# A change to a kernel

A Trainium2 kernel in Tile. Each change is traced through the code before it is run; then its result is given, and at the end why.

## The inputs

From the reference program:

~~~python
D_MODEL = 2048
BATCH = 1
SEQ = 512
DEPTH = 1
HEAD_DIM = 128
D_MIX = D_MODEL
FOX_HEADS = 8
NSA_HEADS = 8
NSA_KV_HEADS = 2
NSA_GROUP = NSA_HEADS // NSA_KV_HEADS
CMP_LEN = 32
CMP_STRIDE = 16
CMP_HIDDEN = 2 * HEAD_DIM
SLC_LEN = 64
SLC_TOPK = 16
WINDOW = 512
Q_BLOCK = 128
D_FF = ((8 * D_MODEL // 3 + 255) // 256) * 256
ROPE_THETA = 10000.0
NORM_EPS = 1e-6
MASK_VALUE = -1e30
SEL_BONUS = 1e6
D_IN = (3 * FOX_HEADS * HEAD_DIM + FOX_HEADS + NSA_HEADS * HEAD_DIM
        + 6 * NSA_KV_HEADS * HEAD_DIM + 3 * NSA_HEADS)
kernel_name = "hymba_fox_nsa_adaln_block"
_drawn_inputs = setup_inputs
def setup_inputs(seed: int = 0) -> dict:
    key = jax.random.key(seed)
    ks = jax.random.split(key, 24)
    f32 = jnp.float32
    nrm = lambda k, shape, s: jax.random.normal(k, shape, f32) * s
    L = DEPTH
    x = jax.random.normal(ks[0], (BATCH, SEQ, D_MODEL), f32)
    c = jax.random.normal(ks[1], (BATCH, D_MODEL), f32)
    offset = jax.random.randint(ks[2], (BATCH, 1), 0, 1024, dtype=jnp.int32)
    positions = offset + jnp.arange(SEQ, dtype=jnp.int32)[None, :]
    return {
        "x": x,
        "c": c,
        "positions": positions,
        "w_ada": nrm(ks[3], (L, D_MODEL, 6 * D_MODEL), 0.5 * D_MODEL ** -0.5),
        "b_ada": nrm(ks[4], (L, 6 * D_MODEL), 0.02),
        "norm_attn": 1.0 + nrm(ks[5], (L, D_MODEL), 0.02),
        "norm_ffn": 1.0 + nrm(ks[6], (L, D_MODEL), 0.02),
        "w_in": nrm(ks[7], (L, D_MODEL, D_IN), D_MODEL ** -0.5),
        "b_fgate": 2.0 + nrm(ks[8], (L, FOX_HEADS), 0.5),
        "cmp_pos": nrm(ks[9], (L, CMP_LEN, HEAD_DIM), 0.02),
        "w_kc1": nrm(ks[10], (L, CMP_LEN * HEAD_DIM, CMP_HIDDEN), (CMP_LEN * HEAD_DIM) ** -0.5),
        "w_kc2": nrm(ks[11], (L, CMP_HIDDEN, HEAD_DIM), CMP_HIDDEN ** -0.5),
        "w_vc1": nrm(ks[12], (L, CMP_LEN * HEAD_DIM, CMP_HIDDEN), (CMP_LEN * HEAD_DIM) ** -0.5),
        "w_vc2": nrm(ks[13], (L, CMP_HIDDEN, HEAD_DIM), CMP_HIDDEN ** -0.5),
        "beta_fox": 1.0 + nrm(ks[14], (L, FOX_HEADS * HEAD_DIM), 0.02),
        "beta_nsa": 1.0 + nrm(ks[15], (L, NSA_HEADS * HEAD_DIM), 0.02),
        "w_out": nrm(ks[16], (L, D_MIX, D_MODEL), D_MIX ** -0.5),
        "w_gate": nrm(ks[17], (L, D_MODEL, D_FF), D_MODEL ** -0.5),
        "w_up": nrm(ks[18], (L, D_MODEL, D_FF), D_MODEL ** -0.5),
        "w_down": nrm(ks[19], (L, D_FF, D_MODEL), D_FF ** -0.5),
        "final_norm": 1.0 + nrm(ks[20], (D_MODEL,), 0.02),
    }
def setup_inputs(seed=0):
    import zlib
    import numpy as np
    out = dict(_drawn_inputs(seed))
    spreads = {}
    factors = {'norm_attn': 8.0,
     'norm_ffn': 8.0,
     'cmp_pos': 8.0,
     'beta_fox': 8.0,
     'beta_nsa': 8.0,
     'final_norm': 2.878}
    for name, (base, spread) in spreads.items():
        noise = np.random.default_rng([zlib.crc32(name.encode()), seed]).standard_normal(out[name].shape)
        drawn = base * np.exp(spread * noise) if base else spread * noise
        out[name] = __import__('jax').numpy.asarray(drawn.astype(out[name].dtype))
    for name, factor in factors.items():
        out[name] = (out[name] * factor).astype(out[name].dtype)
    return out
~~~

## The kernel

This version passes the check below. Parts that the changes do not touch are left out, as marked.

~~~python
from contextlib import ExitStack
import numpy as np
import concourse.bass as bass
import concourse.tile as tile
from concourse import mybir
from concourse._compat import with_exitstack
F32 = mybir.dt.float32
F32R = mybir.dt.float32r
I32 = mybir.dt.int32
AF = mybir.ActivationFunctionType
OP = mybir.AluOpType
AX = mybir.AxisListType
P = 128
T = 512
NT = T // P
D = 2048
ND = D // P
DFF = 5632
HD = 128
FH = 8
NH = 8
EPS = 1e-6
ADW = 8
LAG = 2
LAGS = (3, 4, 5), (2, 3, 4)
R_C, R_D, R_F, R_V = 1.0, 1.2, 1.0, 0.6
SCALE = HD ** -0.5
NCMP = 31
C_QF, C_KF, C_VF, C_FL = 0, 1024, 2048, 3072
C_QN, C_KC, C_VC = 3080, 4104, 4360
C_KS, C_VS, C_KW, C_VW, C_GN = 4616, 4872, 5128, 5384, 5640
D_IN = 5664
MAGIC = 12582912.0
TWO_PI = 6.283185307179586
PI_C = 3.1415925
GC = 0.7978845608028654
K_ID, K_FRQ, K_NEG, K_ONE = 0, 128, 129, 257
K_TRI, K_CM, K_CN = 258, 770, 898
K_ALL = 1026
# ... lines 40 to 56 left out
def _pi_parts():
    out, rest = [], TWO_PI
    for _ in range(3):
        e = 2.0 ** (np.floor(np.log2(rest)) - 7)
        v = np.floor(rest / e) * e
        out.append(float(v))
        rest -= v
    out.append(float(np.float32(rest)))
    return out
@with_exitstack
def hymba_block(ctx: ExitStack, tc: tile.TileContext, x, c, positions, w_ada, b_ada, norm_attn,
# ... lines 68 to 74 left out
    def pool(stack, name, bufs=1, **kw):
        return stack.enter_context(tc.tile_pool(name=name, bufs=bufs, **kw))
    con = pool(ctx, "con")
# ... lines 78 to 82 left out
    def uid(s):
        n_uid[0] += 1
        return f"{s}_{n_uid[0]}"
    SETS = {"mm": 4, "s": 3, "o": 1}
    BANKS_A = ["mm"] * 4
    BANKS_B = ["s", "s", "s", "o"]
    ctx.enter_context(tc.manual_schedule(engines={mybir.EngineType.SP}))
    def bank(tag, shape=(P, T)):
        return ps.tile(list(shape), F32, tag=tag, name=uid("ps" + tag), bufs=SETS[tag])
    def split_ap(t):
        return t.bitcast(F32)
    cs = con.tile([P, K_TRI], F32, name="cs")
# ... lines 95 to 97 left out
    ident_r = con.tile([P, P], F32R, name="ident_r")
    mneg_r = con.tile([P, P], F32R, name="mneg_r")
    st = ExitStack()
    early = pool(st, "early")
    st.enter_context(tc.manual_schedule())
    crow = early.tile([P, ND], F32, name="crow")
    nc.sync.dma_start(crow, c[0].rearrange("(p j) -> p j", j=ND))
    xtok = {}
    for t in range(NT):
        for g in range(2):
            xt = early.tile([P, D // 2], F32, tag="adw", name=uid("xtok"), bufs=ADW)
            nc.sync.dma_start(xt, x[t * P:(t + 1) * P, g * 1024:(g + 1) * 1024])
            xtok[t, g] = xt
    rows1 = early.tile([P, P], F32, name="rows1")
# ... lines 112 to 114 left out
    rows2 = early.tile([64, P], F32, name="rows2")
# ... lines 116 to 119 left out
    posi = early.tile([P, T], I32, name="posi")
    nc.gpsimd.dma_start(posi, positions.to_broadcast([P, T]))
    bfg = con.tile([P, FH], F32, name="bfg")
    nc.gpsimd.dma_start(bfg, b_fgate.to_broadcast([P, FH]))
    sl = con.tile([P, ND], F32, name="sl")
    se = con.tile([P, ND], F32, name="se")
# ... lines 126 to 129 left out
    def rstd_of(ssum, n, name):
        v = con.tile([P, NT], F32, name=name)
        r = con.tile([P, NT], F32, name=name + "r")
        s = con.tile([P, NT], F32, name=name + "s")
        nc.vector.tensor_scalar(v, ssum, 1.0 / n, EPS, op0=OP.mult, op1=OP.add)
        nc.scalar.activation(s, v, AF.Sqrt)
        nc.vector.tensor_scalar(v, v, -0.5, None, op0=OP.mult)
        nc.vector.reciprocal(r, s)
        nc.vector.tensor_tensor(s, r, r, op=OP.mult)
        nc.vector.tensor_tensor(s, s, v, op=OP.mult)
        nc.vector.scalar_tensor_tensor(r, s, 1.5, r, op0=OP.add, op1=OP.mult)
        return r
    def rows_of(r, tag, name):
        b = bank(tag)
        for t in range(NT):
            nc.tensor.matmul(b[:, t * P:(t + 1) * P], r[:, t:t + 1].to_broadcast([P, P]), ident,
                             start=True, stop=True)
        s = con.tile([P, T], F32, tag="rbc", name=uid(name), bufs=1)
        nc.scalar.copy(s, b)
        return s
    ssq = con.tile([P, NT], F32, name="ssq")
    ssq4 = early.tile([P, NT, 4], F32, name="ssq4")
    xT = early.tile([P, ND, T], F32, name="xT")
    tags = BANKS_A + BANKS_B
    for t in range(NT):
        for g in range(4):
            src = xtok[t, g // 2][:, g % 2 * T:(g % 2 + 1) * T]
# ... lines 157 to 160 left out
            junk = early.tile([P, T], F32, tag="mt", name=uid("junk"), bufs=2)
# ... lines 162 to 164 left out
            else:
                nc.vector.scalar_tensor_tensor(junk, src, 1.0, src, op0=OP.mult, op1=OP.mult,
                                               accum_out=ssq4[:, t, g:g + 1])
                nc.scalar.copy(dst, b)
    nc.vector.tensor_reduce(ssq, ssq4, axis=AX.X, op=OP.add)
    vec = con.tile([P, P + 64], F32, name="vec")
    b = bank("s")
    nc.tensor.transpose(b[:, 0:P], rows1, ident)
    nc.vector.tensor_copy(vec[:, 0:P], b[:, 0:P])
    b = bank("s")
    nc.tensor.transpose(b[:, 0:64], rows2, ident[0:64, 0:64])
    nc.vector.tensor_copy(vec[:, P:], b[:, 0:64])
    b_mod = vec[:, 0:96]
    n_attn, n_ffn = vec[:, 96:112], vec[:, 112:128]
    beta = vec[:, 128:144]
    fin = vec[:, 144:160]
    posT = vec[:, 160:192]
    rstd1 = rows_of(rstd_of(ssq, D, "rs1"), "mm", "rbc1")
    mod = con.tile([P, 96], F32, name="mod")
    def load_w(parts, ct, nk=2, extra=None, src=None, width=T, bufs=3):
        halves = fetch_w(parts, ct, nk, extra, src, width, bufs)
        return halves()
    def fetch_w(parts, ct, nk=2, extra=None, src=None, width=T, bufs=3):
        pl = src or wts
        wr = pl.tile([P, nk, width], F32, tag="wr", name=uid("wr"), bufs=bufs)
        w = 0
        for part, n in parts:
            nc.sync.dma_start(wr[:, :, w:w + n], part(ct * nk * P, nk))
            w += n
        def halves(lo=nc.vector):
            wh = pl.tile([P, nk, width], F32R, tag="wh", name=uid("wh"), bufs=2)
            wl = pl.tile([P, nk, width], F32R, tag="wl", name=uid("wl"), bufs=2)
            todo = [(slice(0, w), wr[:, :, 0:w])]
            if extra is not None:
                e = extra[:, ct * nk:(ct + 1) * nk, :]
                todo.append((slice(w, w + e.shape[2]), e))
            for s, v in todo:
                nc.scalar.copy(wh[:, :, s], v)
                lo.tensor_tensor(wl[:, :, s], v, split_ap(wh)[:, :, s], op=OP.subtract)
            return wh, wl
        return halves
    def cols(wd, c0, n):
        def f(r0, nk):
            return wd[r0:r0 + nk * P, c0:c0 + n].rearrange("(k p) n -> p k n", p=P)
        return (f, n)
    def cols2(wd, c0, step, cnt, n):
        return [cols(wd, c0 + i * step, n) for i in range(cnt)]
    def mm_ws(dst, wh, wl, k, w0, ah, al, first, last):
        w = slice(w0, w0 + P)
        nc.tensor.matmul(dst, wh[:, k, w], ah, start=first, stop=False)
        nc.tensor.matmul(dst, wh[:, k, w], al, start=False, stop=False)
        nc.tensor.matmul(dst, wl[:, k, w], ah, start=False, stop=last)
    def mm_as(dst, wh, wl, ah, al, first, last, **kw):
        nc.tensor.matmul(dst, ah, wh, start=first, stop=False, **kw)
        nc.tensor.matmul(dst, al, wh, start=False, stop=False, **kw)
        nc.tensor.matmul(dst, ah, wl, start=False, stop=last, **kw)
    def gemm(parts, a, nchunk, outs, extra=None, order=None, n_ada=0, n_cmp=0, n_att=0, k0=0, k1=None,
             hook=None):
        order = list(range(nchunk)) if order is None else order
        for ct in range(k0 // 2, (nchunk if k1 is None else k1) // 2):
            wh, wl = load_w(parts, order[2 * ct] // 2, extra=extra)
            pump(side_ada, n_ada)
            pump(side_cmp, n_cmp)
            pieces = [x for o in outs for x in bank_pieces(o)]
            for n, piece in enumerate(pieces):
                for k in range(2):
                    i = ct * 2 + k
                    piece(wh, wl, k, a[order[i]], i == 0, i == nchunk - 1)
                if 2 * n + 2 in (len(pieces) - len(pieces) % 2, 2 * len(pieces)):
                    att.run(n_att)
            if hook is not None:
                hook(ct)
    def bank_pieces(out):
        kind, w0, n, b = out
        def ws(wh, wl, k, ahl, first, last):
            mm_ws(b, wh, wl, k, w0, *ahl, first, last)
        def tok(t):
            ts = slice(t * P, (t + 1) * P)
            def f(wh, wl, k, ahl, first, last):
                ah, al = ahl[0][:, ts], ahl[1][:, ts]
                if kind == "as":
                    mm_as(b[t][:, 0:n], wh[:, k, w0:w0 + n], wl[:, k, w0:w0 + n], ah, al, first, last)
                else:
                    pick = [v[:, k, 0:3 * P].rearrange("p (a b) -> p a b", b=P)[:, 0::2, :]
                            if kind == "as02" else v[:, k, w0:w0 + n] for v in (wh, wl)]
                    mm_as(b[t // 2][:, t % 2, :], pick[0], pick[1], ah, al,
                          first and t % 2 == 0, last, skip_group_check=True)
            return f
        return [ws] if kind == "ws" else [tok(t) for t in range(NT)]
    class Attention:
        def __init__(self):
            self.queue, self.wait, self.pv, self.credit = [], [], None, 0.0
        def step(self):
            if self.pv is not None:
                self.pv()
                self.pv = None
            if len(self.wait) >= LAG or (self.wait and not self.queue):
                it = self.wait.pop(0)
                it[1]()
                self.pv = it[2]
            if self.queue:
                it = self.queue.pop(0)
                it[0]()
                self.wait.append(it)
        def busy(self):
            return bool(self.queue or self.wait or self.pv)
        def run(self, n):
            self.credit += n
            while self.credit >= 1:
                self.credit -= 1
                if self.busy():
                    self.step()
        def drain(self):
            while self.busy():
                self.step()
    att = Attention()
    side_ada, side_cmp = [], []
    def pump(side, n):
        while n and side:
            try:
                next(side[0])
                n -= 1
            except StopIteration:
                side.pop(0)
    def ada_block(pl, sec, j, width, nj, raw, tag, bufs, pe=False):
        acc = pl.tile([P, width], F32, tag="acc", name=uid("acc"), bufs=2048 // (4 * width))
        c0 = sec * D + j * width
        src = w_ada[:, c0:c0 + width].rearrange("(p q) n -> p q n", q=ND)
        n = width // P
        b = bank("mm") if pe else None
        fresh, opened = True, False
        for q0 in range(0, ND, nj):
            wr = raw.tile([P, nj, width], F32, tag=tag, name=uid("ad"), bufs=bufs)
            nc.sync.dma_start(wr, src[:, q0:q0 + nj, :])
            for q in range(nj):
                s = sl[:, q0 + q:q0 + q + 1]
                if pe and q % 2:
                    for i in range(n):
                        nc.tensor.matmul(b[:, i:i + 1], wr[:, q, i * P:(i + 1) * P], s,
                                         start=not opened, stop=False, skip_group_check=True)
                        opened = True
                elif fresh:
                    nc.vector.tensor_scalar(acc, wr[:, q, :], s, None, op0=OP.mult)
                    fresh = False
                else:
                    nc.vector.scalar_tensor_tensor(acc, wr[:, q, :], s, acc, op0=OP.mult, op1=OP.add)
            yield
        b = b or bank("mm" if pe else "s")
        for i in range(n):
            nc.tensor.matmul(b[:, i:i + 1], acc[:, i * P:(i + 1) * P], one_col, start=not opened, stop=True,
                             skip_group_check=True)
        m0 = sec * ND + j * n
        nc.vector.tensor_tensor(mod[:, m0:m0 + n], b[:, 0:n], b_mod[:, m0:m0 + n], op=OP.add)
    a_vec = con.tile([P, 2, ND], F32, name="a_vec")
    def scale_vec(which, i0, n):
        s0 = (1 if which == 0 else 4) * ND + i0
        nv = n_attn if which == 0 else n_ffn
        nc.vector.scalar_tensor_tensor(a_vec[:, which, i0:i0 + n], mod[:, s0:s0 + n], 1.0,
                                       nv[:, i0:i0 + n], op0=OP.add, op1=OP.mult)
    def act_tile(name, i):
        h = act.tile([P, T], F32R, tag="ah", name=uid(name + "h"), bufs=ND)
        l = act.tile([P, T], F32R, tag="al", name=uid(name + "l"), bufs=ND)
        return h, l
    def modulate(which, i, src, rb, pl):
        return modulate_b(*modulate_a(which, i, src, rb, pl))
    def modulate_a(which, i, src, rb, pl):
        sh = mod[:, (0 if which == 0 else 3) * ND + i:(0 if which == 0 else 3) * ND + i + 1]
        t = pl.tile([P, T], F32, tag="mt", name=uid("mt"), bufs=2)
        nc.vector.scalar_tensor_tensor(t, src, a_vec[:, which, i:i + 1], rb, op0=OP.mult, op1=OP.mult)
        h, l = act_tile("u", i)
        nc.scalar.activation(h, t, AF.Identity, bias=sh)
        return h, l, t, sh
    def modulate_b(h, l, t, sh):
        nc.vector.scalar_tensor_tensor(l, t, sh, split_ap(h), op0=OP.add, op1=OP.subtract)
        return h, l
    cosT = sinT = None
    def tables():
# ... lines 342 to 346 left out
        cosT = con.tile([P, T], F32, tag="cos", name="cosT")
        sinT = con.tile([P, T], F32, tag="sin", name="sinT")
        ang = early.tile([P, T], F32, name="ang")
# ... lines 350 to 353 left out
        for dst, turn in ((sinT, 0.0), (cosT, 0.25)):
            kk = early.tile([P, T], F32, tag="kk", name=uid("kk"))
# ... lines 356 to 380 left out
    NJ = ND // 2
    def w_pair(j):
        return (fetch_w(p_s0, j), fetch_w(p_s1, j, src=early, width=3 * P, bufs=2)) if j < NJ else None
    def units(j, halves):
        out = []
        for (wh, wl), outs in zip(halves, (o_s0, o_s1)):
            out += [[(wh, wl, k, o) for o in outs] for k in range(2)]
        if j == NJ - 1:
            out = out[2:] + out[:2]
        return [x for part in out for x in part]
    xsp = dram.tile([ND, P, T], F32, name="xsp")
    SLOTS = 8 * NJ
    def due(step, what):
        for n in range(7, SLOTS, 8):
            if step == n + LAGS[n == SLOTS - 1][what]:
                return n
    def on_dve(n):
        return n % 2 == 0
    tiles, accs, accs2, sums, halves, fetched, todo = {}, {}, {}, {}, {}, {}, []
    extra_work = tables()
    step = 0
    while step < SLOTS + 6 or todo:
        j, r = divmod(step, 8)
        if j < NJ:
            sec, q0 = (1, 0)[r // 4], 4 * (r % 4)
            tiles[step] = early.tile([P, 4, 256], F32, tag="adw", name=uid("ad"), bufs=ADW)
# ... lines 407 to 411 left out
        if 0 <= n < SLOTS:
            key, q0 = n // 4, 4 * (n % 4)
            if q0 == 0:
                accs[key] = early.tile([P, 256], F32, tag="acc", name=uid("acc"), bufs=4)
# ... lines 416 to 422 left out
            for q in (2,) if on_dve(n) else (2, 3):
                sc1 = sl[:, q0 + q:q0 + q + 1]
                if q0 + q == 2:
                    accs2[key] = early.tile([P, 256], F32, tag="acc2", name=uid("acc2"), bufs=4)
                    nc.scalar.activation(accs2[key], tiles[n][:, q, :], AF.Copy, scale=sc1)
                else:
                    tm = early.tile([P, 256], F32, tag="tm", name=uid("tm"), bufs=2)
# ... lines 430 to 470 left out
    at = ExitStack()
    pa = pool(at, "pa")
    pb = pool(at, "pb")
    ca = pa.tile([P, K_ALL - K_CM], F32, name="ca")
    nc.sync.dma_start(ca, cst[:, K_CM:])
    cmask, cneg = ca[:, 0:P], ca[:, P:]
    def sc_tile(name):
        return pa.tile([P, T], F32, tag="sc", name=uid(name), bufs=5)
    def pair(tag, bufs, name, shape=(P, T)):
        return (pa.tile(list(shape), F32R, tag=tag + "h", name=uid(name + "h"), bufs=bufs),
                pa.tile(list(shape), F32R, tag=tag + "l", name=uid(name + "l"), bufs=bufs))
    def roped(src, dst, scale, ct, snt, n):
        sw = sc_tile("sw")[:, 0:n]
        r = sc_tile("r")[:, 0:n]
        nc.scalar.activation(sw[0:64], src[64:128], AF.Copy, scale=scale)
        nc.scalar.activation(sw[64:128], src[0:64], AF.Copy, scale=scale)
        nc.vector.scalar_tensor_tensor(r, src, scale, ct, op0=OP.mult, op1=OP.mult)
        nc.gpsimd.tensor_tensor(sw, sw, snt, op=OP.mult)
        nc.gpsimd.tensor_tensor(r, r, sw, op=OP.add)
        h, l = dst
        nc.scalar.copy(h, r)
        nc.vector.tensor_tensor(l, r, split_ap(h), op=OP.subtract)
    def evac_pair(src, dst, scale=None):
        h, l = dst
        if scale is None:
            nc.scalar.copy(h, src)
            nc.vector.tensor_tensor(l, src, split_ap(h), op=OP.subtract)
        else:
            nc.scalar.activation(h, src, AF.Copy, scale=scale)
            nc.vector.scalar_tensor_tensor(l, src, scale, split_ap(h), op0=OP.mult, op1=OP.subtract)
    qn = {}
    kn = {}
# ... lines 503 to 505 left out
    def v_tiles():
        return (pb.tile([P, NT, 256], F32R, tag="vh", name=uid("vh"), bufs=2),
                pb.tile([P, NT, 256], F32R, tag="vl", name=uid("vl"), bufs=2))
    def v_banks():
        return [bank("mm", (P, 2, 256)) for _ in range(2)]
    def v_evac(bks):
        vt = v_tiles()
        for i in range(2):
            evac_pair(bks[i], (vt[0][:, 2 * i:2 * i + 2, :], vt[1][:, 2 * i:2 * i + 2, :]))
        return vt
    def q_tmp(name):
        return pa.tile([P, T], F32, tag="qh", name=uid(name), bufs=6)
    kch = pa.tile([P, 2, 32], F32R, name="kch")
    kcl = pa.tile([P, 2, 32], F32R, name="kcl")
    vch = pa.tile([P, 2, P], F32R, name="vch")
    vcl = pa.tile([P, 2, P], F32R, name="vcl")
    def compress(which, w1, w2d):
        A = pb.tile([P, 2, 16, 2, 32], F32, tag="pt" + "hl"[which], name=uid("cA"), bufs=1)
        for g in range(2):
            for s in range(2):
                nc.vector.tensor_tensor(
                    A[:, s, :, g, :], S0[2 * which + g].rearrange("p (b l) -> p l b", l=16),
                    posT[:, 16 * s:16 * s + 16].unsqueeze(2).to_broadcast([P, 16, 32]), op=OP.add)
        yield
        hb = [bank("s", (P, 2, NCMP)) for _ in range(2)]
        for l0 in range(0, 32, 2):
            wr = pa.tile([P, 2, 256], F32, tag="ql", name=uid("w1"), bufs=6)
            nc.sync.dma_start(wr, w1[l0 * P:(l0 + 2) * P, :].rearrange("(l p) n -> p l n", p=P))
            for l in range(l0, l0 + 2):
                s = l // 16
                for m in range(2):
                    nc.tensor.matmul(hb[m], wr[:, l - l0, m * P:(m + 1) * P],
                                     A[:, s, l % 16, :, s:s + NCMP], start=l == 0, stop=l == 31)
            yield
        w2 = q_tmp("w2")[:, 0:2 * P].rearrange("p (m n) -> p m n", n=P)
        nc.sync.dma_start(w2, w2d.rearrange("(m p) n -> p m n", p=P))
        ht = pa.tile([P, 2, 2, 32], F32, name=f"ht{which}")
        nc.vector.memset(ht, 0.0)
        for m in range(2):
            g1 = pa.tile([P, 2, NCMP], F32, tag="g1", name=uid("g1"))
            g2 = pa.tile([P, 2, NCMP], F32, tag="g2", name=uid("g2"))
            nc.scalar.copy(g1, hb[m])
            nc.vector.tensor_tensor(g2, g1, g1, op=OP.mult)
            nc.vector.tensor_scalar(g2, g2, 0.044715 * GC, GC, op0=OP.mult, op1=OP.add)
            nc.vector.tensor_tensor(g2, g2, g1, op=OP.mult)
            nc.scalar.activation(g2, g2, AF.Tanh)
            nc.vector.tensor_scalar(g2, g2, 1.0, 0.5, op0=OP.add, op1=OP.mult)
            nc.vector.tensor_tensor(ht[:, m, :, 0:NCMP], g1, g2, op=OP.mult)
        yield
        if which == 0:
            b = bank("s", (P, 2, 32))
            for m in range(2):
                nc.tensor.matmul(b, w2[:, m, :], ht[:, m], start=m == 0, stop=m == 1)
            sw = pa.tile([P, 2, 32], F32, name="kcsw")
            kr = pa.tile([P, 2, 32], F32, name="kcr")
            nc.vector.memset(kr, 0.0)
            nc.scalar.copy(sw[0:64], b[64:128])
            nc.scalar.copy(sw[64:128], b[0:64])
            for g in range(2):
                nc.vector.tensor_tensor(kr[:, g, 0:NCMP], b[:, g, 0:NCMP], cosT[:, 31::16], op=OP.mult)
                nc.vector.tensor_tensor(sw[:, g, 0:NCMP], sw[:, g, 0:NCMP], sinT[:, 31::16], op=OP.mult)
                nc.vector.tensor_tensor(kr[:, g, 0:NCMP], kr[:, g, 0:NCMP], sw[:, g, 0:NCMP], op=OP.add)
            nc.scalar.copy(kch, kr)
            nc.vector.tensor_tensor(kcl, kr, split_ap(kch), op=OP.subtract)
        else:
            for g in range(2):
                b = bank("s", (P, P))
                for m in range(2):
                    hr = pa.tile([P, 4, 32], F32, tag="hr", name=uid("hr"), bufs=1)
                    nc.vector.tensor_copy(hr, ht[:, m, g:g + 1, :].to_broadcast([P, 4, 32]))
                    nc.tensor.matmul(b, hr.rearrange("p a b -> p (a b)"), w2[:, m, :],
                                     start=m == 0, stop=m == 1)
                evac_pair(b, (vch[:, g, :], vcl[:, g, :]))
        yield
    side_cmp.append(compress(0, w_kc1, w_kc2))
    side_cmp.append(compress(1, w_vc1, w_vc2))
    wsm = q_tmp("wsm").rearrange("p (k n) -> p k n", n=32)
    nc.sync.dma_start(wsm[:, :, 0:8], w_in[:, C_FL:C_FL + 8].rearrange("(k p) n -> p k n", p=P))
    nc.sync.dma_start(wsm[:, :, 8:32], w_in[:, C_GN:C_GN + 24].rearrange("(k p) n -> p k n", p=P))
    tri = q_tmp("tri")
    nc.sync.dma_start(tri, cst[:, K_TRI:K_TRI + T])
    bks = [bank("mm", (P, 288)) for _ in range(NT)]
    gemm(cols2(w_in, C_VS, 512, 2, P), u, ND, [("as", 0, 288, bks)], extra=wsm, n_cmp=2)
    zsm = pa.tile([P, NT, 32], F32, name="zsm")
    vn = {0: v_tiles()}
    for t in range(NT):
        nc.scalar.copy(zsm[:, t, :], bks[t][:, 256:288])
        evac_pair(bks[t][:, 0:256], (vn[0][0][:, t, :], vn[0][1][:, t, :]))
    lf = pa.tile([P, NT, 8], F32, name="lf")
    la = pa.tile([P, NT, 8], F32, name="la")
    lb = pa.tile([P, NT, 8], F32, name="lb")
# ... lines 597 to 600 left out
    nc.vector.tensor_scalar(lb, lf, 0.0, None, op0=OP.min)
    nc.vector.tensor_tensor(lf, lb, la, op=OP.subtract)
    gate = pa.tile([P, NT, 24], F32, name="gate")
    nc.scalar.activation(gate, zsm[:, :, 8:32], AF.Exp, scale=-1.0)
# ... lines 605 to 610 left out
    cumd = dram.tile([8, 4, T], F32, name="cumd")
    cum = [pa.tile([8, T], F32R, tag="sc", name=f"cum{i}", bufs=5) for i in range(4)]
    nc.scalar.copy(cum[0], b[0:8, :])
    nc.vector.tensor_tensor(cum[1], b[0:8, :], split_ap(cum[0]), op=OP.subtract)
    for i in range(2):
        nc.vector.tensor_scalar(cum[2 + i], split_ap(cum[i]), -1.0, None, op0=OP.mult)
    for i in range(4):
        nc.gpsimd.dma_start(cumd[:, i, :], split_ap(cum[i]))
    side_ada.extend(ada_block(pa, sec, j, 512, 2, wts, "wr", 3) for sec in (2, 3, 4) for j in range(4))
    def z_qn(g, **kw):
        Z = [bank("mm") for _ in range(4)]
        gemm([cols(w_in, C_QN + 512 * g, 512)], u, ND, [("ws", i * P, P, Z[i]) for i in range(4)], **kw)
        for i in range(4):
            qn[4 * g + i] = pair("q", 6, "qn")
            roped(Z[i], qn[4 * g + i], SCALE, cosT, sinT, T)
    z_qn(0, n_cmp=3, n_ada=1)
    pump(side_cmp, 1000)
    osp = dram.tile([FH + NH, P, T], F32, name="osp")
    osum = {}
    of = {}
    def branch_items(qp, kp, vp, v0, gcol, bias, pv_done, obank, first, pre=None):
        box = {}
        def score(t):
            def f():
                n = (t + 1) * P
                qs = slice(t * P, n)
                s = bank("s")[:, 0:n]
                nc.tensor.matmul(s, qp[0][:, qs], kp[0][:, 0:n], start=True, stop=False)
                nc.tensor.matmul(s, qp[0][:, qs], kp[1][:, 0:n], start=False, stop=False)
                nc.tensor.matmul(s, qp[1][:, qs], kp[0][:, 0:n], start=False, stop=False)
                if bias is not None:
                    L, R, r0 = bias
                    nc.tensor.matmul(s, L[r0:r0 + 4, qs], R[r0:r0 + 4, 0:n], start=False, stop=False)
                nc.tensor.matmul(s[:, qs], ident_r, mneg_r, start=False, stop=True)
                mx = pa.tile([P, 1], F32, tag="mx", name=uid("mx"), bufs=4)
                ls = pa.tile([P, 1], F32, tag="ls", name=uid("ls"), bufs=4)
                nc.vector.tensor_reduce(mx, s, axis=AX.X, op=OP.max, negate=True)
                p = sc_tile("p")[:, 0:n]
                nc.scalar.activation(p, s, AF.Exp, bias=mx, accum_out=ls)
                nc.vector.reciprocal(ls, ls)
                if gcol is not None:
                    nc.vector.tensor_tensor(ls, ls, gate[:, t, gcol:gcol + 1], op=OP.mult)
                nc.vector.tensor_scalar(p, p, ls, None, op0=OP.mult)
                box["p", t] = p
            return f
        def flip(t):
            def f():
                if t == 0:
                    box["h"] = pb.tile([P, NT, T], F32R, tag="pth", name=uid("pth"), bufs=1)
                    box["l"] = pb.tile([P, NT, T], F32R, tag="ptl", name=uid("ptl"), bufs=1)
                qs = slice(t * P, (t + 1) * P)
                tb = bank("s", (P, NT, P))
                for k in range(t + 1):
                    nc.tensor.transpose(tb[:, k, :], box["p", t][:, k * P:(k + 1) * P], ident)
                nc.scalar.copy(box["h"][:, 0:t + 1, qs], tb[:, 0:t + 1, :])
                nc.vector.tensor_tensor(box["l"][:, 0:t + 1, qs], tb[:, 0:t + 1, :],
                                        split_ap(box["h"])[:, 0:t + 1, qs], op=OP.subtract)
            return f
        def pv():
            if first:
                obank["o"] = bank("o")
                if pre is not None:
                    pre(obank["o"])
            for k in range(NT):
                vh, vl = vp[0][:, k, v0:v0 + P], vp[1][:, k, v0:v0 + P]
                o = obank["o"][:, k * P:]
                nc.tensor.matmul(o, vh, box["h"][:, k, k * P:], start=first and pre is None and k == 0,
                                 stop=False)
                nc.tensor.matmul(o, vh, box["l"][:, k, k * P:], start=False, stop=False)
                nc.tensor.matmul(o, vl, box["h"][:, k, k * P:], start=False,
                                 stop=pv_done is not None and k == NT - 1)
            if pv_done is not None:
                pv_done(obank["o"])
        return [(score(t), flip(t), pv if t == NT - 1 else None) for t in range(NT)]
    def head_out(grp, h):
        def f(ob):
            keep = grp == 0 and h >= FH - 2
            o = pb.tile([P, T], F32, tag="of", name=uid("of"), bufs=2) if keep else sc_tile("o")
            nc.scalar.copy(o, ob)
            if not keep:
                nc.scalar.dma_start(osp[8 * grp + h], o)
            of[h] = o
            if h == 0:
                osum[grp] = [pa.tile([P, T], F32, tag="osum", name=f"osum{grp}")]
                nc.scalar.activation(osum[grp][0], ob, AF.Square)
                return
            sq = sc_tile("sq")
            nc.scalar.activation(sq, ob, AF.Square)
            if keep and h == FH - 1:
                osum[grp].append(sq)
            else:
                nc.gpsimd.tensor_tensor(osum[grp][0], osum[grp][0], sq, op=OP.add)
        return f
    def sum_rstd(tiles, n, tag, name):
        b = bank(tag)
        for i, a in enumerate(tiles):
            for t in range(NT):
                nc.tensor.matmul(b[:, t:t + 1], a[:, t * P:(t + 1) * P], one_col, start=i == 0 and t == 0,
                                 stop=i == len(tiles) - 1, skip_group_check=True)
        return rstd_of(b[:, 0:NT], n, name)
    def nsa_items(g):
        box = {}
        def score(t):
            def f():
                qs = slice(t * P, (t + 1) * P)
                sb = bank("s", (P, 4, 32))
                for i in range(4):
                    q = qn[4 * g + i]
                    nc.tensor.matmul(sb[:, i, :], q[0][:, qs], kch[:, g, :], start=True, stop=False)
                    nc.tensor.matmul(sb[:, i, :], q[0][:, qs], kcl[:, g, :], start=False, stop=False)
                    nc.tensor.matmul(sb[:, i, :], q[1][:, qs], kch[:, g, :], start=False, stop=True)
                p = sc_tile("pc")[:, 0:P].rearrange("p (h b) -> p h b", b=32)
                mneg = cneg[:, 32 * t:32 * t + 32][:, None, :].to_broadcast([P, 4, 32])
                mone = cmask[:, 32 * t:32 * t + 32][:, None, :].to_broadcast([P, 4, 32])
                nc.vector.tensor_tensor(p, sb, mneg, op=OP.add)
                m4 = pa.tile([P, 4], F32, tag="m4", name=uid("m4"), bufs=2)
                nc.vector.tensor_reduce(m4, p, axis=AX.X, op=OP.max)
                nc.vector.tensor_tensor(p, p, m4.unsqueeze(2).to_broadcast([P, 4, 32]), op=OP.subtract)
                nc.scalar.activation(p, p, AF.Exp)
                nc.vector.tensor_tensor(p, p, mone, op=OP.mult)
                nc.vector.tensor_reduce(m4, p, axis=AX.X, op=OP.add)
                nc.vector.tensor_scalar(m4, m4, 1e-30, None, op0=OP.max)
                nc.vector.reciprocal(m4, m4)
                nc.vector.tensor_tensor(m4, m4, gate[:, t, 12 * g:12 * g + 12:3], op=OP.mult)
                nc.vector.tensor_tensor(p, p, m4.unsqueeze(2).to_broadcast([P, 4, 32]), op=OP.mult)
                box["p", t] = p
            return f
        def flip(t):
            def f():
                if t == 0:
                    box["c"] = pair("k", 6, "pc")
                qs = slice(t * P, (t + 1) * P)
                tb = bank("s", (P, P))
                nc.tensor.transpose(tb, box["p", t].rearrange("p h b -> p (h b)"), ident)
                evac_pair(tb, (box["c"][0][:, qs], box["c"][1][:, qs]))
            return f
        items = [(score(t), flip(t), None) for t in range(NT)]
        def cmp_pv(i):
            def f(ob):
                r = slice(32 * i, 32 * i + 32)
                pch, pcl = box["c"]
                nc.tensor.matmul(ob, vch[r, g, :], pch[r, :], start=True, stop=False)
                nc.tensor.matmul(ob, vch[r, g, :], pcl[r, :], start=False, stop=False)
                nc.tensor.matmul(ob, vcl[r, g, :], pch[r, :], start=False, stop=False)
            return f
        for i in range(4):
            h = 4 * g + i
            ob = {}
            items += branch_items(qn[h], kn["s", g], vn[g], 0, 3 * h + 1, None, None, ob, True, cmp_pv(i))
            items += branch_items(qn[h], kn["w", g], vn[g], P, 3 * h + 2, None, head_out(1, h), ob, False)
        return items
    att.queue += nsa_items(0)
    bks = v_banks()
    bkk = bank("mm")
    gemm(cols2(w_in, C_VS + P, 256, 3, P), u, ND, [("ws", P, P, bkk), ("as02", 0, 2 * P, bks)],
         n_ada=1, n_att=R_C)
# ... lines 767 to 770 left out
    att.queue += nsa_items(1)
    rs_n = {}
    L = R = None
    y = {}
    def mix_chunk(src, i, rb):
        nc.vector.scalar_tensor_tensor(src, src, beta[:, i:i + 1], rb, op0=OP.mult, op1=OP.mult)
        h, l = act_tile("y", i)
        nc.scalar.copy(h, src)
        eng = nc.gpsimd if i % 2 else nc.vector
        eng.tensor_tensor(l, src, split_ap(h), op=OP.subtract)
        y[i] = (h, l)
    def reload(i):
        o = sc_tile("or")
        nc.sync.dma_start(o, osp[i])
        return o
    def mix_nsa():
        while "r" not in rs_n:
            yield
        rb = rows_of(rs_n["r"], "s", "rbn")
        yield
        for h in range(NH):
            mix_chunk(reload(8 + h), 8 + h, rb)
            yield
    side_mix = [mix_nsa()]
    def mix_hook(ct):
        if ct >= 1:
            pump(side_mix, 1 if ct == 1 else 2)
    for pr in range(4):
        Z = [bank("mm") for _ in range(4)]
# ... lines 800 to 802 left out
        for i in range(2):
            q = pair("q", 6, "qf")
            evac_pair(Z[i], q, SCALE)
            k = pair("k", 6, "kf")
            evac_pair(Z[2 + i], k)
            qk.append((q, k))
        bks = v_banks()
        gemm([cols(w_in, C_VF + 256 * pr, 256)], u, ND, [("as2", 0, 256, bks)], n_ada=1, n_att=R_V,
             hook=mix_hook if pr == 3 else None)
        vf = v_evac(bks)
        if pr % 2 == 0:
            L = con.tile([P, T], F32R, tag="cos", name=uid("L"))
            R = con.tile([P, T], F32R, tag="sin", name=uid("R"))
            nc.vector.memset(split_ap(L), 1.0)
            nc.vector.memset(split_ap(R), 1.0)
            for i in range(4):
                h = 2 * pr + i
                nc.gpsimd.dma_start(split_ap(L)[32 * i:32 * i + 2, :], cumd[h, 0:2, :])
                nc.gpsimd.dma_start(split_ap(R)[32 * i + 2:32 * i + 4, :], cumd[h, 2:4, :])
        if pr == 0:
            att.queue.append((lambda: None,
                              lambda: rs_n.update(r=sum_rstd(osum[1], NH * HD, "s", "rsn")), None))
        for i in range(2):
            h = 2 * pr + i
            att.queue += branch_items(qk[i][0], qk[i][1], vf, i * P, None, (L, R, 32 * (h % 4)),
                                      head_out(0, h), {}, True)
    while "r" not in rs_n:
        att.step()
    pump(side_mix, 1000)
    def out_group(i0, n, tags):
        Z = [bank(t) for t in tags[:n]]
        return [cols(w_out, i0 * P, n * P)], y, ND, [("ws", m * P, P, Z[m]) for m in range(n)]
    order = list(range(8, 16)) + [6, 7, 0, 1, 2, 3, 4, 5]
    g0 = out_group(0, 4, BANKS_A)
    gemm(*g0, order=order, n_ada=2, n_att=1.25, k1=8)
    att.drain()
    rb = rows_of(sum_rstd(osum[0], FH * HD, "o", "rsf"), "o", "rbf")
    fox = order[8:]
    def fox_hook(ct):
        for h in fox[2 * ct:2 * ct + 2]:
            mix_chunk(of[h] if h >= FH - 2 else reload(h), h, rb)
    g1 = out_group(4, 2, BANKS_B)
    gemm(*g1, order=order, n_ada=1, k1=8, hook=fox_hook)
    pump(side_ada, 1000)
    at.close()
    ft = ExitStack()
    pf = pool(ft, "pf")
    hT = [pf.tile([P, T], F32, name=f"hT{i}") for i in range(ND)]
    def add_sq(src, i, acc, name):
        if i == 0:
            acc.append(pf.tile([P, T], F32, tag="osum", name=name))
            nc.scalar.activation(acc[0], src, AF.Square)
            return
        sq = pf.tile([P, T], F32, tag="sq", name=uid("sq"), bufs=3)
        nc.scalar.activation(sq, src, AF.Square)
        if i < ND - 2:
            nc.gpsimd.tensor_tensor(acc[0], acc[0], sq, op=OP.add)
        else:
            acc.append(sq)
    def res_add(i0, Z, sec, acc, name):
        for m in range(len(Z)):
            i = i0 + m
            nc.vector.scalar_tensor_tensor(hT[i], Z[m], mod[:, sec * ND + i:sec * ND + i + 1], hT[i],
                                           op0=OP.mult, op1=OP.add)
            if acc is not None:
                add_sq(hT[i], i, acc, name)
    hsum = []
    for i0, n, g in ((0, 4, g0), (4, 2, g1), (6, 4, BANKS_A), (10, 4, BANKS_B), (14, 2, BANKS_A)):
        k0 = 8 if i0 < 6 else 0
        if i0 >= 6:
            g = out_group(i0, n, g)
        def x_hook(ct):
            if ct == k0 // 2 + 2:
                for i in range(i0, i0 + n):
                    nc.sync.dma_start(hT[i], xsp[i])
        gemm(*g, order=order, k0=k0, hook=x_hook)
        res_add(i0, [o[3] for o in g[3]], 2, hsum, "hsum")
    scale_vec(1, 0, ND)
    rb = rows_of(sum_rstd(hsum, D, "mm", "rs2"), "mm", "rb2")
    u2 = [modulate(1, i, hT[i], rb, pf) for i in range(ND)]
    side_ada.extend(ada_block(pf, 5, j, 512, 2, wts, "wr", 3) for j in range(4))
    phases = [range(0, 3), range(3, 6), range(6, 9), range(9, 11)]
    fsum = []
    which = [0]
    def banks4():
        which[0] ^= 1
        return [bank(t) for t in (BANKS_A if which[0] else BANKS_B)]
    for ph in phases:
        a = []
        for g in ph:
            G = banks4()
            gemm([cols(w_gate, 512 * g, 512)], u2, ND, [("ws", m * P, P, G[m]) for m in range(4)], n_ada=1)
            sg = []
            for m in range(4):
                s = pf.tile([P, T], F32, tag="sg", name=uid("sg"), bufs=5)
                nc.scalar.activation(s, G[m], AF.Silu)
                sg.append(s)
            U = banks4()
            gemm([cols(w_up, 512 * g, 512)], u2, ND, [("ws", m * P, P, U[m]) for m in range(4)], n_ada=1)
            for m in range(4):
                nc.vector.tensor_tensor(sg[m], sg[m], U[m], op=OP.mult)
                h = pf.tile([P, T], F32R, tag="fh", name=uid("fh"), bufs=12)
                l = pf.tile([P, T], F32R, tag="fl", name=uid("fl"), bufs=12)
                nc.scalar.copy(h, sg[m])
                nc.vector.tensor_tensor(l, sg[m], split_ap(h), op=OP.subtract)
                a.append((h, l))
        nk = 4 * len(ph)
        for g in range(4):
            Z = banks4()
            gemm([cols(w_down[512 * ph[0]:], 512 * g, 512)], a, nk,
                 [("ws", m * P, P, Z[m]) for m in range(4)])
            res_add(4 * g, Z, 5, fsum if ph is phases[-1] else None, "fsum")
    rf = sum_rstd(fsum, D, "mm", "rs3")
    for i in range(ND):
        nc.scalar.activation(hT[i], hT[i], AF.Copy, scale=fin[:, i:i + 1])
    for t in range(NT):
        for g in range(4):
# ... lines 920 to 922 left out
            ot = pf.tile([P, T], F32, tag="sg", name=uid("ot"), bufs=5)
# ... lines 924 to 929 left out
_INS = ["x", "c", "positions", "w_ada", "b_ada", "norm_attn", "norm_ffn", "w_in", "b_fgate", "cmp_pos",
        "w_kc1", "w_kc2", "w_vc1", "w_vc2", "beta_fox", "beta_nsa", "w_out", "w_gate", "w_up", "w_down",
        "final_norm"]
def kernel(**inputs):
# ... lines 934 to 937 left out
    for name in _INS + ["cst"]:
        a = _constants() if name == "cst" else np.ascontiguousarray(inputs[name])
        arrays[f"in_{name}_dram"] = a
        args.append(nc.dram_tensor(f"in_{name}_dram", a.shape, mybir.dt.from_np(a.dtype),
                                   kind="ExternalInput").ap())
    args.append(nc.dram_tensor("out_0_dram", (1, T, D), F32, kind="ExternalOutput").ap())
# ... lines 944 to 948 left out
~~~

## The check

Each version is built for the chip and then run in the instruction-level simulator with its race detector on. The run must end, and the outputs must be finite and agree with the reference within bounds. A version can fail by a data race, a semaphore race, a deadlock, NaN or inf, wrong values, a read of memory that it has not written, or a refusal by the build. The simulator fills memory that was never written with NaN and refuses most reads of bytes that still belong to an earlier tile. Tile gives a tile its slot at its first write; tiles of one tag take their slots in the order in which the code first writes them, while other ready work may be reordered; a deadlock over slots is found when the kernel is built.

## Change 1, to the kernel above

~~~diff
--- before.py
+++ after.py
@@ -139,12 +139,11 @@
         nc.vector.tensor_tensor(s, s, v, op=OP.mult)
         nc.vector.scalar_tensor_tensor(r, s, 1.5, r, op0=OP.add, op1=OP.mult)
         return r
-    def rows_of(r, tag, name):
+    def rows_of(r, tag, s):
         b = bank(tag)
         for t in range(NT):
             nc.tensor.matmul(b[:, t * P:(t + 1) * P], r[:, t:t + 1].to_broadcast([P, P]), ident,
                              start=True, stop=True)
-        s = con.tile([P, T], F32, tag="rbc", name=uid(name), bufs=1)
         nc.scalar.copy(s, b)
         return s
     ssq = con.tile([P, NT], F32, name="ssq")
@@ -179,8 +178,9 @@
     beta = vec[:, 128:144]
     fin = vec[:, 144:160]
     posT = vec[:, 160:192]
-    rstd1 = rows_of(rstd_of(ssq, D, "rs1"), "mm", "rbc1")
+    rstd1 = rows_of(rstd_of(ssq, D, "rs1"), "mm", early.tile([P, T], F32, name="rstd1"))
     mod = con.tile([P, 96], F32, name="mod")
+    spare, n_split = [], [0]
     def load_w(parts, ct, nk=2, extra=None, src=None, width=T, bufs=3):
         halves = fetch_w(parts, ct, nk, extra, src, width, bufs)
         return halves()
@@ -192,8 +192,13 @@
             nc.sync.dma_start(wr[:, :, w:w + n], part(ct * nk * P, nk))
             w += n
         def halves(lo=nc.vector):
-            wh = pl.tile([P, nk, width], F32R, tag="wh", name=uid("wh"), bufs=2)
-            wl = pl.tile([P, nk, width], F32R, tag="wl", name=uid("wl"), bufs=2)
+            n_split[0] += 1
+            if spare and n_split[0] % 3 == 0:
+                both = spare[0].tile([P, 2, nk, width], F32R, tag="wx", name=uid("wx"), bufs=1)
+                wh, wl = both[:, 0], both[:, 1]
+            else:
+                wh = pl.tile([P, nk, width], F32R, tag="wh", name=uid("wh"), bufs=2)
+                wl = pl.tile([P, nk, width], F32R, tag="wl", name=uid("wl"), bufs=2)
             todo = [(slice(0, w), wr[:, :, 0:w])]
             if extra is not None:
                 e = extra[:, ct * nk:(ct + 1) * nk, :]
@@ -520,7 +525,7 @@
     vch = pa.tile([P, 2, P], F32R, name="vch")
     vcl = pa.tile([P, 2, P], F32R, name="vcl")
     def compress(which, w1, w2d):
-        A = pb.tile([P, 2, 16, 2, 32], F32, tag="pt" + "hl"[which], name=uid("cA"), bufs=1)
+        A = pb.tile([P, 2, 16, 2, 32], F32, tag="wx", name=uid("cA"), bufs=1)
         for g in range(2):
             for s in range(2):
                 nc.vector.tensor_tensor(
@@ -625,9 +630,9 @@
             roped(Z[i], qn[4 * g + i], SCALE, cosT, sinT, T)
     z_qn(0, n_cmp=3, n_ada=1)
     pump(side_cmp, 1000)
+    spare.append(pb)
     osp = dram.tile([FH + NH, P, T], F32, name="osp")
     osum = {}
-    of = {}
     def branch_items(qp, kp, vp, v0, gcol, bias, pv_done, obank, first, pre=None):
         box = {}
         def score(t):
@@ -656,47 +661,39 @@
         def flip(t):
             def f():
                 if t == 0:
-                    box["h"] = pb.tile([P, NT, T], F32R, tag="pth", name=uid("pth"), bufs=1)
-                    box["l"] = pb.tile([P, NT, T], F32R, tag="ptl", name=uid("ptl"), bufs=1)
-                qs = slice(t * P, (t + 1) * P)
+                    for c in "hl":
+                        box[c] = pb.tile([P, 3 * NT + 1, P], F32R, tag="pt" + c, name=uid("pt"), bufs=1)
                 tb = bank("s", (P, NT, P))
                 for k in range(t + 1):
                     nc.tensor.transpose(tb[:, k, :], box["p", t][:, k * P:(k + 1) * P], ident)
-                nc.scalar.copy(box["h"][:, 0:t + 1, qs], tb[:, 0:t + 1, :])
-                nc.vector.tensor_tensor(box["l"][:, 0:t + 1, qs], tb[:, 0:t + 1, :],
-                                        split_ap(box["h"])[:, 0:t + 1, qs], op=OP.subtract)
+                evac_pair(tb[:, 0:t + 1, :], [box[c][:, t:4 * t + 1:3, :] for c in "hl"])
             return f
         def pv():
             if first:
                 obank["o"] = bank("o")
                 if pre is not None:
                     pre(obank["o"])
-            for k in range(NT):
-                vh, vl = vp[0][:, k, v0:v0 + P], vp[1][:, k, v0:v0 + P]
-                o = obank["o"][:, k * P:]
-                nc.tensor.matmul(o, vh, box["h"][:, k, k * P:], start=first and pre is None and k == 0,
-                                 stop=False)
-                nc.tensor.matmul(o, vh, box["l"][:, k, k * P:], start=False, stop=False)
-                nc.tensor.matmul(o, vl, box["h"][:, k, k * P:], start=False,
-                                 stop=pv_done is not None and k == NT - 1)
+            n = 3 * NT
+            for i, (vi, pi, k) in enumerate([(vi, 0, k) for k in range(NT) for vi in range(2)]
+                                            + [(0, 1, k) for k in range(NT)]):
+                nc.tensor.matmul(obank["o"][:, k * P:], vp[vi][:, k, v0:v0 + P],
+                                 box["hl"[pi]][:, 4 * k:3 * k + NT, :], start=first and pre is None and i == 0,
+                                 stop=pv_done is not None and i == n - 1)
             if pv_done is not None:
                 pv_done(obank["o"])
         return [(score(t), flip(t), pv if t == NT - 1 else None) for t in range(NT)]
     def head_out(grp, h):
         def f(ob):
-            keep = grp == 0 and h >= FH - 2
-            o = pb.tile([P, T], F32, tag="of", name=uid("of"), bufs=2) if keep else sc_tile("o")
+            o = sc_tile("o")
             nc.scalar.copy(o, ob)
-            if not keep:
-                nc.scalar.dma_start(osp[8 * grp + h], o)
-            of[h] = o
+            nc.scalar.dma_start(osp[8 * grp + h], o)
             if h == 0:
                 osum[grp] = [pa.tile([P, T], F32, tag="osum", name=f"osum{grp}")]
                 nc.scalar.activation(osum[grp][0], ob, AF.Square)
                 return
             sq = sc_tile("sq")
             nc.scalar.activation(sq, ob, AF.Square)
-            if keep and h == FH - 1:
+            if grp == 0 and h == FH - 1:
                 osum[grp].append(sq)
             else:
                 nc.gpsimd.tensor_tensor(osum[grp][0], osum[grp][0], sq, op=OP.add)
@@ -786,7 +783,7 @@
     def mix_nsa():
         while "r" not in rs_n:
             yield
-        rb = rows_of(rs_n["r"], "s", "rbn")
+        rb = rows_of(rs_n["r"], "s", pa.tile([P, T], F32, tag="osum", name="rbn"))
         yield
         for h in range(NH):
             mix_chunk(reload(8 + h), 8 + h, rb)
@@ -832,18 +829,19 @@
     def out_group(i0, n, tags):
         Z = [bank(t) for t in tags[:n]]
         return [cols(w_out, i0 * P, n * P)], y, ND, [("ws", m * P, P, Z[m]) for m in range(n)]
-    order = list(range(8, 16)) + [6, 7, 0, 1, 2, 3, 4, 5]
+    order = list(range(8, 16)) + list(range(8))
     g0 = out_group(0, 4, BANKS_A)
     gemm(*g0, order=order, n_ada=2, n_att=1.25, k1=8)
     att.drain()
-    rb = rows_of(sum_rstd(osum[0], FH * HD, "o", "rsf"), "o", "rbf")
+    rb = rows_of(sum_rstd(osum[0], FH * HD, "o", "rsf"), "o", pa.tile([P, T], F32, tag="osum", name="rbf"))
     fox = order[8:]
     def fox_hook(ct):
         for h in fox[2 * ct:2 * ct + 2]:
-            mix_chunk(of[h] if h >= FH - 2 else reload(h), h, rb)
+            mix_chunk(reload(h), h, rb)
     g1 = out_group(4, 2, BANKS_B)
     gemm(*g1, order=order, n_ada=1, k1=8, hook=fox_hook)
     pump(side_ada, 1000)
+    spare.clear()
     at.close()
     ft = ExitStack()
     pf = pool(ft, "pf")
@@ -878,7 +876,7 @@
         gemm(*g, order=order, k0=k0, hook=x_hook)
         res_add(i0, [o[3] for o in g[3]], 2, hsum, "hsum")
     scale_vec(1, 0, ND)
-    rb = rows_of(sum_rstd(hsum, D, "mm", "rs2"), "mm", "rb2")
+    rb = rows_of(sum_rstd(hsum, D, "mm", "rs2"), "mm", pf.tile([P, T], F32, tag="osum", name="rb2"))
     u2 = [modulate(1, i, hT[i], rb, pf) for i in range(ND)]
     side_ada.extend(ada_block(pf, 5, j, 512, 2, wts, "wr", 3) for j in range(4))
     phases = [range(0, 3), range(3, 6), range(6, 9), range(9, 11)]
~~~

### Trace

**Step 1, the hunks in order.**
- `rows_of` takes its target `s`. The `con` tag "rbc" (2048 B) goes.
- `rstd1` becomes an untagged tile in `early`. `spare` and `n_split` are new.
- `halves`: every third split, once `spare` is filled, uses tag "wx" in `pb`, shape [P,2,2,512].
- `compress`: `A` moves from "pth"/"ptl" to "wx".
- `spare.append(pb)` after the compression. `of` goes.
- `flip`/`pv`: packed tiles [P,13,P] in "pth"/"ptl", and a reordered matmul list.
- `head_out`: every head goes through `sc_tile` and `osp`.
- `mix_nsa`: `rbn` becomes a `pa` tile of tag "osum".
- The order is 8..15, 0..7. `rbf` is in `pa` "osum", and `fox_hook` always reloads.
- `spare.clear()` before `at.close()`. `rb2` is in `pf` "osum".

**Step 2, packed index.** `evac_pair` writes `box[c][:, t:4 * t + 1:3, :]`. For t=0 that is slot 0; for t=1 slots 1,4; for t=3 slots 3,6,9,12. So (t,k) sits at t+3k. The read `4 * k:3 * k + NT` gives k=0: 0..3, k=1: 4..6, k=2: 8,9, k=3: 12. Each is t=k..3 at t+3k, written before it is read. Slots 7, 10 and 11 are never touched. Values hold.

**Step 3, `pv` matmuls.** Is a two-dim output with a three-dim moving operand accepted? "as02" already does this with `b[t // 2][:, t % 2, :]` against `pick[0]` of [P,2,128], a form built by the passing kernel. The first matmul (i=0, k=0) covers all 512 columns with start. For the compressed heads `pre` opened the bank with start. The twelve products are the same as before: hi·hi, lo·hi, hi·lo. The last one issued carries stop. No fault.

**Step 4, "wx".** `A` is 2·16·2·32·4 = 8192 B and `both` is 2·2·512·4 = 8192 B. Compression 1 starts only when generator 0 is exhausted, so A(0)'s last matmul precedes A(1)'s first write in code. `pump(side_cmp, 1000)` finishes both before `spare` is filled. Later `both` tiles are read by matmuls of their own chunk, ahead of the next one's write. `both[:, 0]` is [P,2,512] as before, and `split_ap` is a bitcast of that view. Closed.

**Step 5, space.** `con` −2048 B; `pb` +8192 −2·1536 −4096 = +1024 B; `early` +2048 B, offset by `con`. Growth is small.

**Step 6, fox reloads.** `head_out` stores each head to `osp[h]` before `reload(h)` reads it. Tile tracks the DRAM tile, and `att.drain()` places all stores earlier in code. Order 0..7 only permutes the contraction, with k0=8 resuming in the same list. Fine.

**Step 7, tag "osum" in `pa`.** `pa = pool(at, "pa")` has bufs=1 and none of the "osum" calls gives bufs, so there is one slot. Its users are `osum1`, `osum0`, `rbn`, `rbf`. In which order does the code first write them? `osum1` is first written at `head_out(1, 0)` and last read by `sum_rstd(osum[1], ...)`. `osum0` is first written by `nc.scalar.activation(osum[grp][0], ob, AF.Square)` at `head_out(0, 0)`. `rbn` is first written by `nc.scalar.copy(s, b)` inside `mix_nsa`, pumped only by `mix_hook` in the pr=3 V gemm or afterwards.

**Step 8, step numbers of the attention queue.** `nsa_items` yields 4 + 4·8 = 36 items, two groups 72 (items 0..71). The rsn item is 72, head 0 of fox is 73..76, head 1 is 77..80. With LAG 2, step s issues score s and flip s−2, and runs the pv of item s−3. So "r" is set at step 74, and `head_out(0, 0)` runs at step 79. A queue that runs dry only makes flips earlier relative to later items.

**Step 9, has step 79 passed before pr=3's V gemm?** The rates of the gemms at the left-out lines (767-770, 800-802) are not printed, so counting runs is not enough. Slot use settles it. Tag "qh"/"ql" has 6 slots. After the early temporaries, the first writes are qn0..qn7, then two qf pairs per `pr`. In the pr=3 iteration the printed `evac_pair(Z[i], q, SCALE)` writes fox pairs 6 and 7, the fifteenth and sixteenth. The sixteenth needs ten earlier pairs released, up to fox pair 1. Pair 1's last reader is the score of item 80, at step 80. The passing kernel builds with these same slots, so step 80 is issued before that evacuation, or its engines would stall on later work. The diff changes neither the rates nor the queue. Step 80 is after step 79, so `osum0` is first written before the pr=3 V gemm, hence before `rbn`.

**Step 10, a run count as cross-check.** Two runs per chunk pair over 8 trips is 16 per gemm. The R_C gemm gives 16 steps, and each V gemm 9.6. If the left-out calls use R_D and R_F, the total is 35.2 after the second query gemm, 60.8 after pr=0 and 86.4 after pr=1. Step 79 then falls in pr=1's V gemm, which agrees with step 9.

**Step 11, consequence.** `rbn` takes the slot only after `osum0` is released. The remaining accesses of `osum0` are `nc.gpsimd.tensor_tensor(osum[grp][0], osum[grp][0], sq, op=OP.add)` for heads up to 6 and the matmuls of `sum_rstd(osum[0], ...)` after `att.drain()`. Heads 6 and 7 are queued only after the pr=3 V gemm. Their squares, exponentials and copies run on ScalarE, behind the `rbn` copy in code order. Per the Trainium skill's PSUM page, the ScalarE queue is strict FIFO. The schedule is manual here, so that order is kept. The copy waits for adds and matmuls that need ScalarE work behind it: a cycle. In the old code `rbn` had its own "rbc" slot, whose previous holder `rstd1` was long dead.

Could data flow alone break the cycle if ready work were reordered? `sum_rstd(osum[0])` does not itself read `rbn`, but tiles of one tag are first written in code order, and further tags ("s", "sc", "al") chain the same way. With in-order ScalarE no escape remains.

**Step 12, the others.** `rbf` follows `osum0`'s last read by `sum_rstd` and would be legal. `rb2` follows `hsum`'s read, and `fsum` comes after `u2`. Both are clean.

**Step 13, weighing.** Arithmetic, shapes and space hold. The one fault is the single "osum" slot, asked for by `rbn` while `osum0` is still accumulating. It does not depend on timing and would be met while the build allots slots. The forecast is a deadlock found at build.

Verdict before the run: it deadlocks (chance of passing: 5 in 100).

### Result

The version deadlocked.

~~~text
DeadlockException: Deadlock detected!
Tile rbn_7669 (needed by I-7675, InstTensorCopy from kernel.py::147) is waiting for a slot of tag 'osum' of pool 'pa' (bufs=1); all of that tag's slots are held by osum0_6062.
Tile or_1460_7812 (needed by I-7813, InstDMACopy from kernel.py::781) is waiting for a slot of tag 'sc' of pool 'pa' (bufs=5); all of that tag's slots are held by or_1438_7710, or_1441_7717, or_1447_7757, or_1450_7764, or_1457_7805.
If the tiles on a line above must be live at the same time, raise bufs= for their tag or give some of them another tag.
  line 942, in kernel: with tile.TileContext(nc) as tc:
~~~

## Trying a fix

Step 7 counted the one `pa` slot of tag "osum" and step 11 found the cycle. The message's first line is that fault: `rbn_7669` waits for the slot of `osum0_6062`. In the second line, five `or` tiles hold every "sc" slot, since `mix_chunk` cannot read them before `rbn` is written.

~~~diff
--- before.py
+++ after.py
@@ -545,5 +545,5 @@
         w2 = q_tmp("w2")[:, 0:2 * P].rearrange("p (m n) -> p m n", n=P)
         nc.sync.dma_start(w2, w2d.rearrange("(m p) n -> p m n", p=P))
-        ht = pa.tile([P, 2, 2, 32], F32, name=f"ht{which}")
+        ht = pa.tile([P, 2, 2, 32], F32, tag="rbn", name=f"ht{which}")
         nc.vector.memset(ht, 0.0)
         for m in range(2):
@@ -784,5 +784,5 @@
         while "r" not in rs_n:
             yield
-        rb = rows_of(rs_n["r"], "s", pa.tile([P, T], F32, tag="osum", name="rbn"))
+        rb = rows_of(rs_n["r"], "s", pa.tile([P, T], F32, tag="rbn", name="rbn"))
         yield
         for h in range(NH):
~~~

`rbn` no longer waits for `osum0`; its slot was last held by `ht1`, whose compression is pumped to its end long before. `ht0` is read before `ht1` is cleared. The main risk is space: the slot costs 2048 B, less two `ht` tiles of 512 B, so `pa` gains 1024 B. With `pb` at +1024 B and `con` at -2048 B, the attention phase returns to the passing kernel's total. A hidden "sc" fault weighs less. Chance of passing: 80 in 100.

The patched version passed the check.

The run confirms that `rbn` with a slot outside "osum" closes the deadlock, and that `rbf` may stay in "osum"; the patched version was not run on a chip. It is a cure. It gives up `rbn`'s reuse of the "osum" slot, costs 1024 B in `pa`, and makes `ht1` wait for the last read of `ht0`. The pass shows that the pools fit, not how much room is left.

## Why change 1 failed

The rule comes from the check's text and the code: a tile of a one-slot tag waits until the previous holder is released, so no work that finishes that holder may wait on the new tile. `osum0` still needs heads 6 and 7, whose tiles come behind the reloads in "sc": `mix_hook` pumps the reloads during the pr=3 V gemm, and those heads are queued only after it. That closes the cycle; the message itself names no head. Before the change, the row tile had its own "rbc" slot in `con`, and `rstd1` was dead by then.

On a chip. The build stops while the instructions are being ordered, so no program exists and nothing reaches a chip.

The trace in hindsight. The forecast was right. Steps 7 to 9 and 11 decided it: one slot, `osum0` first written at step 79, `rbn` requested before heads 6 and 7 are queued.

Step 11 has no printed support for "The schedule is manual here": the standing call names only `engines={mybir.EngineType.SP}`, and the full `tc.manual_schedule()` belongs to `st`, whose end is not printed. A FIFO engine queue does not fix the order in which the builder schedules. Step 9's "or its engines would stall on later work" leans on the same in-order premise, so its proof is not complete on the printed lines, though its conclusion is borne out by the message. The "sc" wait, which the step mentions only in passing, is in the message beside the "osum" wait.

Step 10 rests on a guess about left-out calls, as it says; its sums 35.2, 60.8 and 86.4 recount. The result settles that `osum0` held the slot when `rbn` asked. The patched version keeps `rbf` and `rb2` in "osum" and passes, so step 12 is borne out.

To carry over. When a temporary is moved onto a one-slot tag shared with a running accumulator, list the first write and last read of every holder in code order, including those pumped from generators. Check that no later work needed to finish the accumulator waits, directly or through another tag, on the new holder.
